# A change to a kernel

A Trainium2 kernel in raw Bass. Each change is traced through the code before it is run; then its result is given, and at the end why.

## The inputs

From the reference program:

~~~python
D_MODEL = 1024
BATCH = 1
SEQ = 2048
DEPTH = 1
CHUNK = 64
PLE_DIM = 256
CONV_DIM = 512
CONV_WIDTH = 31
N_HEADS = 8
N_KV_HEADS = 2
HEAD_DIM = 64
ATTN_DIM = N_HEADS * HEAD_DIM
KV_DIM = N_KV_HEADS * HEAD_DIM
GROUP = N_HEADS // N_KV_HEADS
WINDOW = 128
WINDOW_CHUNKS = WINDOW // CHUNK
ROPE_THETA = 10000.0
D_FF = 2816
FFN_CONV_WIDTH = 3
N_BRANCHES = 2
EPS = 1e-6
IN_DIM = 2 * CONV_DIM + ATTN_DIM + 2 * KV_DIM + N_BRANCHES * D_MODEL
kernel_name = "hybrid_conformer_swa_sink_gated_block"
_drawn_inputs = setup_inputs
def setup_inputs(seed: int = 0) -> dict:
    key = jax.random.key(seed)
    ks = jax.random.split(key, 24)
    L, D = DEPTH, D_MODEL
    gain = lambda k, n: 1.0 + _normal(k, (L, n), 0.05)
    return {
        "x": _normal(ks[0], (BATCH, SEQ, D), 1.0),
        "p": _normal(ks[1], (DEPTH, BATCH, SEQ, PLE_DIM), 1.0),
        "positions": (jnp.arange(SEQ, dtype=jnp.int32)[None, :]
                      + jax.random.randint(ks[2], (BATCH, 1), 0, 1024, dtype=jnp.int32)),
        "g_pre_mix": gain(ks[3], D),
        "w_in": _normal(ks[4], (L, D, IN_DIM), D ** -0.5),
        "conv_dw_w": _normal(ks[5], (L, CONV_WIDTH, CONV_DIM), CONV_WIDTH ** -0.5),
        "conv_dw_b": _normal(ks[6], (L, CONV_DIM), 0.02),
        "conv_ln_g": gain(ks[7], CONV_DIM),
        "conv_ln_b": _normal(ks[8], (L, CONV_DIM), 0.02),
        "w_conv_out": _normal(ks[9], (L, CONV_DIM, D), CONV_DIM ** -0.5),
        "attn_sinks": _normal(ks[10], (L, N_HEADS), 1.0),
        "w_attn_out": _normal(ks[11], (L, ATTN_DIM, D), ATTN_DIM ** -0.5),
        "w_out": _normal(ks[12], (L, D, D), D ** -0.5),
        "g_post_mix": gain(ks[13], D),
        "g_pre_ffn": gain(ks[14], D),
        "w_up": _normal(ks[15], (L, D, 2 * D_FF), D ** -0.5),
        "ffn_dw_w": _normal(ks[16], (L, FFN_CONV_WIDTH, D_FF), FFN_CONV_WIDTH ** -0.5),
        "ffn_dw_b": _normal(ks[17], (L, D_FF), 0.02),
        "w_down": _normal(ks[18], (L, D_FF, D), D_FF ** -0.5),
        "g_post_ffn": gain(ks[19], D),
        "w_ple": _normal(ks[20], (L, PLE_DIM, D), PLE_DIM ** -0.5),
        "w_ple_gate": _normal(ks[21], (L, D, D), D ** -0.5),
    }
def setup_inputs(seed=0):
    import zlib
    import numpy as np
    out = dict(_drawn_inputs(seed))
    spreads = {}
    factors = {'conv_ln_b': 3.695, 'attn_sinks': 8.0, 'ffn_dw_b': 5.066}
    for name, (base, spread) in spreads.items():
        noise = np.random.default_rng([zlib.crc32(name.encode()), seed]).standard_normal(out[name].shape)
        drawn = base * np.exp(spread * noise) if base else spread * noise
        out[name] = __import__('jax').numpy.asarray(drawn.astype(out[name].dtype))
    for name, factor in factors.items():
        out[name] = (out[name] * factor).astype(out[name].dtype)
    return out
~~~

## The kernel

This version passes the check below. Parts that the changes do not touch are left out, as marked.

~~~python
from contextlib import ExitStack
import numpy as np
import concourse.bass as bass
from concourse import mybir
F32 = mybir.dt.float32
F32R = mybir.dt.float32r
I32 = mybir.dt.int32
ALU = mybir.AluOpType
ACT = mybir.ActivationFunctionType
AX = mybir.AxisListType
ds = bass.ds
P = 128
D = 1024
# ... lines 14 to 17 left out
KD_ = D // P
# ... lines 19 to 24 left out
PAIRS = HEADS // 2
CH = 64
# ... lines 27 to 29 left out
FB = (0, 8, 16, NF)
FN = 8
PLE = 256
NP = PLE // P
EPS = 1e-6
SCALE = HD ** -0.5
SLOTS = 3
B_GLU = 0
# ... lines 38 to 56 left out
EARLY = 1
EARLY_TILES = 4
# ... lines 59 to 79 left out
ORDER = block_order()
PLACE = {cb: n for n, cb in enumerate(ORDER)}
# ... lines 82 to 86 left out
for _n, (_c, _b) in enumerate(ORDER):
# ... lines 88 to 91 left out
    _loads[_n % SLOTS] += 16 if _fresh else 32
    _stores[_n % SLOTS] += 32 if _fresh else 0
    LOADED.append(_loads[_n % SLOTS])
    STORED.append(_stores[_n % SLOTS])
assert len(ORDER) == NB * CHUNKS and _count == NB
def ple_first_tile(c):
    return EARLY_TILES if c == EARLY else 0
def ple_count(c, j):
    return sum(KD_ - ple_first_tile(i) for i in range(c)) + j + 1 - ple_first_tile(c)
COLS = {}
def _col(name, n):
# ... lines 103 to 109 stand in the diff
def norm_order():
    order = [(X, 0), (LN, 0)]
    for c in range(CHUNKS):
        if c + 1 < CHUNKS:
            order.append((X, c + 1))
# ... lines 115 to 125 left out
LAST_DIRECT = (POST, CHUNKS - 1), (PF, CHUNKS - 1)
# ... lines 127 to 132 left out
TWO_PI = 2 * np.pi
C1 = 6.28125
C2 = float(np.floor((TWO_PI - C1) * 2 ** 20) / 2 ** 20)
C3 = float(np.float32(TWO_PI - C1 - C2))
MAGIC = 1.5 * 2 ** 23
PI_IN = 3.1415925
def build_kernel(nc, x, p, positions, weights, columns, identity, split_weights, ple_early, out):
    with ExitStack() as ctx:
# ... lines 141 to 146 left out
        def sb(name, shape, dt, at=None):
            n = 4 * int(np.prod(shape[1:]))
            return nc.alloc_sbuf_tensor_at(name, shape, dt, offset=region(n) if at is None else at)
        K = 1024
        w_hi = sb("w_hi", [P, SLOTS, 8, P], F32R)
        at = region(SLOTS * 4 * K)
        w_lo = sb("w_lo", [P, SLOTS, 8, P], F32R, at)
        w_stage = sb("w_stage", [P, SLOTS, 8, P], F32, at)
        u_hi = sb("u_hi", [P, KD_, T], F32R)
        u_lo = sb("u_lo", [P, KD_, T], F32R)
        at = region(32 * K)
        ca_hi = sb("ca_hi", [P, KD_, T], F32R, at)
        ca_lo = sb("ca_lo", [P, KD_, T], F32R, at + 16 * K)
        f_hi = sb("f_hi", [P, FN, T], F32R, at)
        f_lo = sb("f_lo", [P, FN, T], F32R, at + 16 * K)
        ple_first = sb("ple_first", [P, 6, T], F32, at + 16 * K)
        ple_rest = sb("ple_rest", [P, 2, T], F32, at + 8 * K)
        at = region(32 * K)
# ... lines 165 to 167 left out
        at = region(16 * K)
        gate_a = sb("gate_a", [P, KD_, T], F32, at)
        acc = sb("acc", [P, KD_, T], F32, at)
        at = region(4 * (NC * (HALO + T) + NC * T))
# ... lines 172 to 182 left out
        at = region(2 * K)
        v_feat = sb("v_feat", [P, T], F32, at)
        r_last = sb("r_last", [P, T], F32, at)
        at = region(8 * K)
# ... lines 187 to 191 left out
        at = region(4 * K)
        sin_t = sb("sin_t", [P, T], F32, at)
        cos_t = sb("cos_t", [P, T], F32, at + 2 * K)
        trig = sb("trig", [P, 2, T], F32, at)
        at = region(4 * K)
# ... lines 197 to 201 left out
        at = region(4 * K)
# ... lines 203 to 206 left out
        at = region(6 * K)
        angle = sb("angle", [P, T], F32, at)
        turns = sb("turns", [P, T], F32, at + 2 * K)
        pos_i = sb("pos_i", [P, T], I32, at + 4 * K)
        at = region(4 * K)
# ... lines 212 to 214 left out
        p_feat = sb("p_feat", [P, NP, T], F32, at)
        u_tmp = sb("u_tmp", [P, 2, T], F32, at)
        at = region(2 * K)
# ... lines 218 to 221 left out
        r_row = sb("r_row", [P, T], F32)
        ident = sb("ident", [P, P], F32)
        ones = sb("ones", [P, P], F32)
# ... lines 225 to 230 stand in the diff
        s_m = sb("s_m", [P, 2 * PAIRS], F32, at + 32 * 1)
        s_neg = sb("s_neg", [P, 2 * PAIRS], F32, at + 32 * 2)
        s_sink = sb("s_sink", [P, 2 * PAIRS], F32, at + 32 * 3)
# ... lines 234 to 236 left out
        ps = ctx.enter_context(nc.psum_tensor("ps", [P, 8, T], F32))
        BC = 7
        GLU_BANK = (1, 3), (0, 2), (1, 3), (4, 5)
        XS = 5
        EARLY_BANK = 1, 0, 2, XS
# ... lines 242 to 254 left out
        def column(name, i=0):
            first, n = COLS[name]
            return col[:, first + i:first + i + 1]
        def column_range(name):
            first, n = COLS[name]
            return col[:, first:first + n]
        def ffn_weight(k):
            return column_range("ffn_w").rearrange("p (t k) -> p t k", k=3)[:, :, k]
        def four(ap):
            return ap.rearrange("p (t n) -> p t n", t=TT)
        def sum_bank(kind, c):
# ... lines 266 to 271 stand in the diff
            q = t // 8
            return B_UP[q] + 2 * (t - FB[q])
        def up_bank(t):
# ... lines 275 to 289 left out
        ident_loaded = sem("ident_loaded")
        const_loaded, xh_loaded, pos_loaded, p_loaded, out_stored = map(
            sem, ("const_loaded", "xh_loaded", "pos_loaded", "p_loaded", "out_stored"))
        x_loaded = [sem(f"x_loaded_{t}") for t in range(TT)]
        w_loaded = [sem(f"w_loaded_{i}") for i in range(SLOTS)]
        w_stored = [sem(f"w_stored_{i}") for i in range(SLOTS)]
        setup = sem("setup")
        block_done = sem("block_done")
        w_hi_ready = sem("w_hi_ready")
        w_lo_ready = sem("w_lo_ready")
        u_scaled, u_hi_ready, u_lo_ready = map(sem, ("u_scaled", "u_hi_ready", "u_lo_ready"))
        row_root, row_square, row_step, bc_ready, s_hi_ready, s_lo_ready = map(
            sem, ("row_root", "row_square", "row_step", "bc_ready", "s_hi_ready", "s_lo_ready"))
        sq_ready, ss_added, ss_zeroed, ssum_done = map(sem, ("sq_ready", "ss_added", "ss_zeroed", "ssum_done"))
        trig_step, trig_ready, trig_done = map(sem, ("trig_step", "trig_ready", "trig_done"))
        glu_sig, glu_done, halo_in, halo_out, conv_tap = map(sem, ("glu_sig", "glu_done", "halo_in", "halo_out", "conv_tap"))
        rope_swapped, rope_step, rope_done, k_halo, v_out, vt_done, v_step, v_ready = map(
            sem, ("rope_swapped", "rope_step", "rope_done", "k_halo", "v_out", "vt_done", "v_step", "v_ready"))
        qk_done, sm_step, sm_ready, exp_done, pn_step, pn_ready, t_done, pt_ready, \
            pv_done, ao_hi, ao_lo, gate_a_ready = map(sem, (
                "qk_done", "sm_step", "sm_ready", "exp_done", "pn_step", "pn_ready",
                "t_done", "pt_ready", "pv_done", "ao_hi", "ao_lo", "gate_a_ready"))
        ln_summed, mean_ready, ln_centred, ln_scaled, silu_ready, c_hi, c_lo = map(
            sem, ("ln_summed", "mean_ready", "ln_centred", "ln_scaled", "silu_ready", "c_hi", "c_lo"))
        gate_b_ready, part_a_ready, merged, yt_ready, y_hi_ready, y_lo_ready, y2_out = map(
            sem, ("gate_b_ready", "part_a_ready", "merged", "yt_ready", "y_hi_ready", "y_lo_ready", "y2_out"))
        mid_step, h_mid, u2_ready, u2_hi, u2_lo = map(sem, ("mid_step", "h_mid", "u2_ready", "u2_hi", "u2_lo"))
        r_ready, gate_scaled, val_scaled = map(sem, ("r_ready", "gate_scaled", "val_scaled"))
        halo_kept, edge_step, edge_ready, tap0_ready, tap1_done, conv3_done, gelu_ready, ft_ready, f_hi_ready, f_lo_ready = map(
            sem, ("halo_kept", "edge_step", "edge_ready", "tap0_ready", "tap1_done", "conv3_done", "gelu_ready", "ft_ready",
                  "f_hi_ready", "f_lo_ready"))
        dn_first, dn_acc, dn_tile, p_hi, p_lo = map(
# ... lines 322 to 330 stand in the diff
        @block.sync
        def _(sp):
            def load_x(c, k):
                sp.dma_start(x_in[:, 2 * k:2 * k + 2], x[c, :, 2 * k:2 * k + 2]).then_inc(x_loaded[k], 16)
            def load_h(c, k):
                sp.dma_start(h[:, 2 * k:2 * k + 2], x[c, :, 2 * k:2 * k + 2]).then_inc(xh_loaded, 16)
            def load_positions(c):
                sp.dma_start(pos_i[:, :], positions[0:1, ds(c * T, T)].broadcast_to([P, T])).then_inc(pos_loaded, 16)
            def load_block(n):
                b = ORDER[n][1]
                slot = n % SLOTS
                if n >= SLOTS:
                    sp.wait_ge(block_done, n - SLOTS + 1)
                    if FRESH[n - SLOTS]:
                        sp.wait_ge(w_stored[slot], STORED[n - SLOTS])
                if FRESH[n]:
                    sp.dma_start(w_stage[:, slot].rearrange("p k n -> p (k n)"), weights[b]).then_inc(w_loaded[slot], 16)
                else:
                    sp.dma_start(w_hi[:, slot].bitcast(F32).rearrange("p k n -> p (k n)"),
                                 split_weights[b, 0]).then_inc(w_loaded[slot], 16)
                    sp.dma_start(w_lo[:, slot].bitcast(F32).rearrange("p k n -> p (k n)"),
                                 split_weights[b, 1]).then_inc(w_loaded[slot], 16)
            def store_block(n):
                b = ORDER[n][1]
                slot = n % SLOTS
                sp.wait_ge(w_lo_ready, FRESH[n])
                sp.dma_start(split_weights[b, 0],
                             w_hi[:, slot].bitcast(F32).rearrange("p k n -> p (k n)")).then_inc(w_stored[slot], 16)
                sp.dma_start(split_weights[b, 1],
# ... lines 360 to 367 stand in the diff
                    store_block(n - (SLOTS - 1))
                rows_with = (GB_BLOCK[7], AT_BLOCK[3], CV_BLOCK[0], CV_BLOCK[1]) if c == 0 else range(B_MRG + 9, B_MRG + 9 + TT)
                if c + 1 < CHUNKS and b in rows_with:
                    sp.wait_ge(silu_ready, (c + 1) * NC)
                    load_x(c + 1, rows_with.index(b))
                if c and 0 <= b - (B_MRG + 2) < TT:
                    sp.wait_ge(out_stored, c * 16 * KD_)
                    load_h(c, b - (B_MRG + 2))
                if c + 1 == CHUNKS and b == B_WO:
                    sp.wait_ge(c_lo, CHUNKS * NC)
                    sp.dma_start(p_feat[:, :, :], p[c]).then_inc(p_loaded, 16)
                if b == B_UP[0] + SLOTS + 3:
                    sp.wait_ge(u2_lo, c * KD_ + KD_)
                    sp.dma_start(p_feat[:, :, :], p[c]).then_inc(p_loaded, 16)
                    if c + 1 < CHUNKS:
                        load_positions(c + 1)
                if n >= SLOTS and ORDER[n - SLOTS] == (EARLY, B_DN[2] + 5):
# ... lines 385 to 391 stand in the diff
                        load_h(0, 2 * (n - PLACE[1, B_GLU + 1]) + k)
                if n == SLOTS - 1:
                    load_positions(0)
                    sp.dma_start(ident[:, :], identity).then_inc(ident_loaded, 16)
                    store_block(0)
        @block.gpsimd
        def _(pool):
            for n in range(len(ORDER)):
                if FRESH[n]:
                    slot = n % SLOTS
                    pool.wait_ge(w_loaded[slot], LOADED[n])
                    nc.gpsimd.tensor_copy(w_hi[:, slot], w_stage[:, slot]).then_inc(w_hi_ready, 1)
                    pool.wait_ge(w_hi_ready, FRESH[n])
                    for k in range(0, 8, 2):
                        last = nc.gpsimd.tensor_tensor(w_lo[:, slot, k:k + 2], w_stage[:, slot, k:k + 2],
# ... lines 407 to 409 left out
        def _(act):
            copy = nc.scalar.activation
            act.wait_ge(setup, SETUPS)
            def done(c, b):
                act.wait_ge(block_done, PLACE[c, b] + 1)
            def square(kind, c, j, src, slot):
                q = SQ_AT[kind, c] + j
                act.wait_ge(ss_added, q + 1)
                copy(sq[:, slot], src, ACT.Square).then_inc(sq_ready, 1)
            def sum_round(kind, c):
                count = NC if kind == LN else KD_ - 1 if (kind, c) in LAST_DIRECT else KD_
                act.wait_ge(ss_added, SQ_AT[kind, c] + count + 2)
                copy(s_hi[:, :], ssum[:, :], ACT.Copy).then_inc(s_hi_ready, 1)
            def mean_round(c):
                act.wait_ge(ln_summed, (c + 1) * (NC - 1))
                copy(s_hi[:, :], ssum[:, :], ACT.Copy).then_inc(mean_hi, 1)
            def sum_root(kind, c, count):
# ... lines 427 to 433 stand in the diff
            def x_squares(c, first, end):
                for j in range(first, end):
                    act.wait_ge(x_loaded[j // 2], (c + 1) * 16)
                    square(X, c, j, x_in[:, j], j % 2)
            def x_norm(c):
                x_squares(c, 0, KD_)
                sum_root(X, c, D)
            def u_tile(c, f):
                if c and f == 0:
                    done(c - 1, GB_BLOCK[KD_ - 1])
                act.wait_ge(u_scaled, c * KD_ + f + 1)
                copy(u_hi[:, f], scaled(c, f), ACT.Copy).then_inc(u_hi_ready, 1)
            def glu_gate(c, j):
                done(c, B_GLU + 2 * j + 1)
                if j >= 2:
                    act.wait_ge(glu_done, c * NC + j - 1)
# ... lines 450 to 455 stand in the diff
            def rope_swap(c, j):
                done(c, B_QKV + j)
                if j >= 2:
                    act.wait_ge(rope_done, c * (PAIRS + 1) + j - 1)
                for q in range(4):
                    last = copy(rope_b[32 * q:32 * q + 32, j % 2], ps[32 * (q ^ 1):32 * (q ^ 1) + 32, qk_bank(c, j)],
                                ACT.Copy)
                last.then_inc(rope_swapped, 1)
            def value_out(c):
                done(c, B_QKV + PAIRS + 1)
                copy(v_feat[:, :], ps[:, V_BANK], ACT.Copy).then_inc(v_out, 1)
            def value_rows(c):
# ... lines 468 to 470 left out
                copy(v_odd[:, :, :], v_new, ACT.Copy).then_inc(v_step, 1)
                act.wait_ge(v_step, c + 1)
                copy(v_even[0:CH, 0:TT], v_new[0:CH], ACT.Copy)
                copy(v_even[CH:P, 1:TT + 1], v_new[CH:P], ACT.Copy).then_inc(v_ready, 1)
# ... lines 475 to 537 left out
            def out_copy(c, j):
                copy(acc[:, j], ps[:, WO_BANK[j]], ACT.Copy).then_inc(y2_out, 1)
# ... lines 540 to 542 left out
            def u2_tile(c, j):
                act.wait_ge(u2_ready, c * KD_ + j + 1)
                copy(y_hi[:, j], u2_tmp[:, j % 2], ACT.Copy).then_inc(u2_hi, 1)
            def h_split(c, j):
                act.wait_ge(h_mid, c * KD_ + j + 1)
                copy(y_hi[:, j], h[:, j], ACT.Identity, bias=0.0, scale=column("g_pre_ffn", j)).then_inc(u2_hi, 1)
            def up(c, t):
# ... lines 550 to 554 left out
                copy(g_conv[:, t % 2], ps[:, up_bank(t)[0]], ACT.Identity, bias=column("ffn_b", t),
                     scale=column("ffn_w", 3 * t + 2)).then_inc(tap0_ready, 1)
                act.wait_ge(conv3_done, 2 * item)
                copy(g_act[:, t % 2], g_conv[:, t % 2], ACT.Gelu_apprx_tanh).then_inc(gelu_ready, 1)
            def up_round(c, t):
# ... lines 560 to 562 left out
                copy(f_hi[:, t % 8], f_tmp[:, t % 2], ACT.Copy).then_inc(f_hi_ready, 1)
            def first_down(c):
                for j in range(KD_):
                    done(c, dn_done(0, j))
                    copy(acc[:, j], ps[:, dn_bank(0, j)], ACT.Copy).then_inc(dn_first, 1)
            def h3_tile(c, j):
# ... lines 569 to 576 stand in the diff
                    act.wait_ge(early_done, j + 1)
                else:
                    done(EARLY, B_WP)
                copy(h[:, KD_ - EARLY_TILES + j], ps[:, EARLY_BANK[j]], ACT.Copy).then_inc(early_out, 1)
            def ple_evict(c, j):
# ... lines 582 to 585 left out
                copy(ple_tile(c, j), ps[:, ple_bank(c, j)], ACT.Copy).then_inc(ple_out, 1)
            def ple_gate(c, j):
                done(c, B_PG + max(j, 3))
                if j >= 2:
                    act.wait_ge(ple_mul, c * KD_ + j - 1)
                copy(ple_sg[:, j % 2], ps[:, PG_BANK[j]], ACT.Sigmoid).then_inc(ple_sig, 1)
            warm_root()
            for k in range(TT):
# ... lines 594 to 606 stand in the diff
                glu_gate(0, j)
            sines(0)
            for j in range(PAIRS + 1):
                rope_swap(0, j)
# ... lines 611 to 757 left out
        def _(pe):
            pe.wait_ge(setup, SETUPS)
            def ready(c, b):
                n = PLACE[c, b]
                if FRESH[n]:
                    pe.wait_ge(w_lo_ready, FRESH[n])
                else:
                    pe.wait_ge(w_loaded[n % SLOTS], LOADED[n])
            def product(bank, c, b, kk, hi, lo, start, stop):
                slot = PLACE[c, b] % SLOTS
# ... lines 768 to 770 left out
            def rounded_there(c, b):
                pe.wait_ge(w_hi_ready, FRESH[PLACE[c, b]])
            def by_rounded(bank, c, b, kk, hi, lo, start):
                slot = PLACE[c, b] % SLOTS
                nc.tensor.matmul(bank, w_hi[:, slot, kk], hi, start=start, stop=False)
                nc.tensor.matmul(bank, w_hi[:, slot, kk], lo, start=False, stop=False)
            def by_remainder(bank, c, b, kk, hi, stop):
                return nc.tensor.matmul(bank, w_lo[:, PLACE[c, b] % SLOTS, kk], hi, start=False, stop=stop)
            def full_block(c, b, bank, hi, lo, between=None, at=4):
                if FRESH[PLACE[c, b]]:
                    rounded_there(c, b)
                    for k in range(8):
                        if k == at and between is not None:
                            between()
                        by_rounded(ps[:, bank], c, b, k, hi[:, k], lo[:, k], k == 0)
                    ready(c, b)
                    for k in range(8):
                        last = by_remainder(ps[:, bank], c, b, k, hi[:, k], k == 7)
                    last.then_inc(block_done, 1)
                    return
                ready(c, b)
                for k in range(8):
                    if k == at and between is not None:
# ... lines 794 to 800 stand in the diff
                        if 2 * i == n and between is not None:
# ... lines 802 to 820 stand in the diff
                    if k == 4 and between is not None:
                        between()
                    if k % (8 // n) == 0:
                        ready(c, b + k * n // 8)
                    slot, first = PLACE[c, b + k * n // 8] % SLOTS, k * n % 8
                    pe.wait_ge(hi_there, count + k + 1)
                    for o in range(n):
                        nc.tensor.matmul(ps[:, banks[o]], w_hi[:, slot, first + o], hi[:, k], start=(k == 0), stop=False)
                        nc.tensor.matmul(ps[:, banks[o]], w_lo[:, slot, first + o], hi[:, k], start=False, stop=False)
                    pe.wait_ge(lo_there, count + k + 1)
                    for o in range(n):
                        last = nc.tensor.matmul(ps[:, banks[o]], w_hi[:, slot, first + o], lo[:, k], start=False,
                                                stop=(k == 7))
                    if (k + 1) * n % 8 == 0:
                        last.then_inc(block_done, 1)
# ... lines 836 to 838 left out
            def token_sums(kind, c):
                bank = ps[:, sum_bank(kind, c)]
                if summed_in_parts((kind, c)):
# ... lines 842 to 845 left out
                    nc.tensor.matmul(bank, ones_r[:, :], s_lo[:, :], start=False, stop=True).then_inc(ssum_done, 1)
                else:
                    pe.wait_ge(ss_added, SQ_AT[kind, c] + (NC if kind == LN else KD_) + 2)
                    nc.tensor.matmul(bank, ones[:, :], ssum[:, :], start=True, stop=True).then_inc(ssum_done, 1)
# ... lines 850 to 859 left out
            def sums_of_last(kind, c):
                pe.wait_ge(sq_ready, SQ_AT[kind, c] + KD_)
                nc.tensor.matmul(ps[:, BC], ones[:, :], sq[:, (KD_ - 1) % 2], start=False, stop=True).then_inc(ssum_done, 1)
# ... lines 863 to 873 stand in the diff
                if c == 0:
                    pe.wait_ge(ident_loaded, 16)
                pe.wait_ge(v_out, c + 1)
# ... lines 877 to 879 left out
            def scores(c, i):
# ... lines 881 to 883 left out
                for s in range(2):
                    for b in range(2):
                        for g in range(2):
                            rows = ds(CH * g, CH)
# ... lines 888 to 894 left out
            def attend(c, i):
                for n in range(2):
# ... lines 897 to 900 left out
                    full_block(c, B_GA + 2 * i + n, GA_BANK + n, u_hi, u_lo,
                               between=(lambda: value_rows(0)) if c == i == n == 0 else None)
# ... lines 903 to 959 left out
            def conv_outs(c, i):
# ... lines 961 to 973 left out
                for k in range(NC):
                    pe.wait_ge(c_lo, c * NC + k + 1)
                    for n in range(2):
                        bank = ps[:, cv_bank(c, i)[n]]
# ... lines 978 to 1008 left out
            def down(c, q, between=None):
                count = FB[q + 1] - FB[q]
# ... lines 1011 to 1043 left out
                for j in range(2 if paired else 0, KD_):
# ... lines 1045 to 1047 left out
                    if c == 0 and count == 8:
                        full_block(c, B_DN[q] + j, dn_bank(q, j), f_hi, f_lo)
                        continue
                    for k in range(count):
                        if (count * j + k) % 8 == 0:
                            ready(c, B_DN[q] + (count * j + k) // 8)
                        at, last = part(j, k)
                        if at % 8 == 7:
                            last.then_inc(block_done, 1)
                        elif k == count - 1:
                            last.then_inc(dn_tile, 1)
            def early_tiles():
# ... lines 1060 to 1073 stand in the diff
                    if k == NP - 1:
                        last.then_inc(early_done if j + 1 < EARLY_TILES else block_done, 1)
            def ple_tiles(c, first, end, between=None):
                for j in range(first, end):
                    if j % 4 == 0:
                        ready(c, B_WP + j // 4)
                    if j - 2 >= ple_first_tile(c):
                        pe.wait_ge(ple_out, ple_count(c, j - 2))
                    for k in range(NP):
                        last = product(ps[:, ple_bank(c, j)], c, B_WP + j // 4, (NP * j + k) % 8, f_hi[:, FN - NP + k],
                                       f_lo[:, FN - NP + k], k == 0, k == NP - 1)
# ... lines 1085 to 1095 left out
            for j in range(NC):
                pe.wait_ge(early_out, (1, 3, 3, 4)[j])
                glu_pair(0, j)
            queries_keys(0)
            for c in range(CHUNKS):
# ... lines 1101 to 1134 left out
                for j in range(4, KD_):
                    if c and more and WO_BANK[j] == XS:
                        pe.wait_ge(row_step, 2 * SUM_AT[X, c + 1] + 1)
                    full_block(c, B_WO + j, WO_BANK[j], y_hi, y_lo,
                               at=6,
                               between=(lambda: sums_but_last(POST, c)) if not more and j == KD_ - 1 else None)
# ... lines 1141 to 1194 left out
                by_tile(c, B_PG, PG_BANK[0:4], y_hi, y_lo, h3_hi, h3_lo, c * KD_,
                        between=(lambda: value_rows(c + 1)) if more else None)
# ... lines 1197 to 1210 left out
        def _(dve):
            V = nc.vector
            dve.sem_inc(ss_added, 2)
            V.memset(ones[:, :], 1.0).then_inc(setup, 1)
            V.memset(prev_bias[:, :], -1e30).then_inc(setup, 1)
            V.memset(kT[:, :], 0.0).then_inc(setup, 1)
            V.memset(v_even[:, :, :], 0.0).then_inc(setup, 1)
# ... lines 1218 to 1223 stand in the diff
                dve.wait_ge(block_done, PLACE[c, b] + 1)
            def sum_rest(kind, c):
                dve.wait_ge(s_hi_ready, PART_AT[kind, c] + 1)
                V.tensor_tensor(s_lo[:, :], ssum[:, :], s_hi[:, :].bitcast(F32), ALU.subtract).then_inc(s_lo_ready, 1)
            def token_norm(kind, c, count):
                at = SUM_AT[kind, c]
                if rounded_with_root((kind, c)):
                    sum_rest(kind, c)
                dve.wait_ge(ssum_done, at + 1)
                if (kind, c) in LAST_DIRECT:
                    dve.sem_inc(ss_added, 1)
                dve.wait_ge(row_root, at + 1)
                step, there = ssum[:, :], r_row[:, :] if kind == X else ps[:, BC]
                if (kind, c) == (X, 0):
                    step = there = ps[:, FIRST_ROOT]
                V.tensor_scalar(step, ps[:, sum_bank(kind, c)], -0.5 / count, -0.5 * EPS, ALU.mult, ALU.add).then_inc(row_step, 1)
                dve.wait_ge(row_step, 2 * at + 1)
                dve.wait_ge(row_square, at + 1)
                V.tensor_tensor(step, step, sq[:, 0], ALU.mult).then_inc(row_step, 1)
                dve.wait_ge(row_step, 2 * at + 2)
                V.scalar_tensor_tensor(there, step, 1.5, r_row[:, :], ALU.add, ALU.mult).then_inc(bc_ready, 1)
                dve.wait_ge(bc_ready, at + 1)
            def zero_sum():
                V.memset(ssum[:, :], 0.0).then_inc(ss_zeroed, 1)
            def add_square(kind, c, j):
# ... lines 1249 to 1252 left out
                V.tensor_tensor(ssum[:, :], ssum[:, :], sq[:, j % 2], ALU.add).then_inc(ss_added, 1)
# ... lines 1254 to 1260 left out
            def square_pair(k):
                dve.wait_ge(x_loaded[k], 16)
                V.tensor_tensor(h[:, TT + k], x_in[:, 2 * k + 1], x_in[:, 2 * k + 1], ALU.mult).then_inc(x_odd, 1)
                dve.wait_ge(x_odd, k + 1)
                dve.wait_ge(x_even, k + 1)
                V.tensor_tensor(h[:, k], h[:, k], h[:, TT + k], ALU.add).then_inc(x_pair, 1)
            def u_tile(c, f):
                V.scalar_tensor_tensor(scaled(c, f), x_in[:, f], column("g_pre_mix", f),
                                       r_row[:, :] if c else ps[:, FIRST_ROOT], ALU.mult, ALU.mult).then_inc(u_scaled, 1)
            def u_rest(c, f):
                dve.wait_ge(u_hi_ready, c * KD_ + f + 1)
                V.tensor_tensor(u_lo[:, f], scaled(c, f), u_hi[:, f].bitcast(F32), ALU.subtract).then_inc(u_lo_ready, 1)
            def u_pair(c, f):
                for n in (f, f + 1):
                    if n >= 2:
                        dve.wait_ge(u_lo_ready, c * KD_ + n - 1)
                    u_tile(c, n)
# ... lines 1278 to 1280 left out
            def trig_link(ins):
                trig_steps[0] += 1
                ins.then_inc(trig_step, 1)
                dve.wait_ge(trig_step, trig_steps[0])
            def angle_start(c):
                dve.wait_ge(pos_loaded, c * 16 + 16)
                trig_link(V.tensor_copy(angle[:, :], pos_i[:, :]))
# ... lines 1288 to 1303 stand in the diff
            conv_chunk = [0]
            def tap(j):
                t = next_tap[j]
# ... lines 1307 to 1309 left out
                first, last, bank = next((f, l, b) for f, (l, b) in zip((0,) + tuple(r[0] + 1 for r in runs), runs) if t <= l)
                dst = ps[:, bank] if t < last else conv_acc[:, j]
                old = ps[:, bank] if t > first else conv_acc[:, j]
                if t == 0:
                    if j >= 2:
                        dve.wait_ge(conv_tap, last_tap[j - 2])
                    V.tensor_scalar(dst, src, column("conv_w", j * TAPS), column("conv_b", j),
                                    ALU.mult, ALU.add).then_inc(conv_tap, 1)
                else:
                    dve.wait_ge(conv_tap, max(last_tap[j], last_tap[j - 2]) if j >= 2 and t == first else last_tap[j])
                    V.scalar_tensor_tensor(dst, src, column("conv_w", t + j * TAPS), old, ALU.mult,
                                           ALU.add).then_inc(conv_tap, 1)
                tapped[0] += 1
                last_tap[j] = tapped[0]
            def taps(n):
                for _ in range(n):
                    pair = (0, 1) if next_tap[1] < TAPS else (2, 3)
                    j = min(pair, key=lambda j: next_tap[j])
                    if next_tap[j] < TAPS:
                        tap(j)
# ... lines 1330 to 1372 left out
            def score_maxima(c, i):
                scores = ps[:, SC:SC + 2].rearrange("p g (n k) -> p (g n) k", k=P)
                dve.wait_ge(qk_done, c * SUB // 2 + i + 1)
                if c == 0 and i == 0:
                    for g in range(2):
                        first = scores[:, 4 * g:4 * g + 2, CH:]
                        last = V.tensor_tensor(first, first, prev_bias[:, :].unsqueeze(1).broadcast_to([P, 2, CH]), ALU.add)
                    sm_link(last)
                sm_link(V.tensor_reduce(s_max[:, :], scores, AX.X, ALU.max))
                sm_link(V.scalar_tensor_tensor(s_m[:, :], s_max[:, :], SCALE, column_range("sinks"), ALU.mult, ALU.max))
                V.tensor_tensor(s_sink[:, :], column_range("sinks"), s_m[:, :], ALU.subtract)
# ... lines 1384 to 1463 left out
            def merge_conv(i):
                done(0, CV_BLOCK[i])
                banks = cv_bank(0, i)
# ... lines 1467 to 1543 left out
            def add_down(c, q, j):
# ... lines 1545 to 1548 left out
                if q == 2 and j % 4 != 3 and not (j == 0 and c + 1 == CHUNKS):
                    tiles = [t for t in range(KD_) if t % 4 != 3]
                    dve.wait_ge(dn_tile, c * len(tiles) + tiles.index(j) + (1 if c + 1 < CHUNKS else 0))
                else:
                    done(c, dn_done(q, j))
                V.tensor_tensor(acc[:, j], acc[:, j], ps[:, dn_bank(q, j)], ALU.add).then_inc(dn_acc, 1)
# ... lines 1555 to 1562 left out
            def ple_add(c, j):
                item = c * KD_ + j + 1
                dve.wait_ge(ple_sig, item)
                if j < ple_first_tile(c):
                    dve.wait_ge(early_loaded, 16)
# ... lines 1568 to 1571 left out
                V.tensor_tensor(ple_t[:, j % 2], ple_tile(c, j), ple_sg[:, j % 2], ALU.mult).then_inc(ple_mul, 1)
                dve.wait_ge(ple_mul, item)
                V.tensor_tensor(h[:, j], h[:, j], ple_t[:, j % 2], ALU.add).then_inc(out_ready, 1)
            zero_sum()
# ... lines 1576 to 1583 stand in the diff
            angle_start(0)
            glu(0, 0)
            dve.wait_ge(glu_done, 1)
            dve.wait_ge(early_out, EARLY_TILES)
            for t in range(12):
                tap(0)
            glu(0, 1)
            dve.wait_ge(glu_done, 2)
# ... lines 1592 to 1606 stand in the diff
                for i in range(SUB // 2):
                    attend(c, i)
                if c == 0:
                    dve.wait_ge(gate_a_ready, KD_)
                    taps(14)
# ... lines 1612 to 1782 left out
    return np.take(w, order, axis=axis)
def weight_stream(w_in, w_conv_out, w_attn_out, w_out, w_up, w_down, w_ple, w_ple_gate):
    tiles = []
    w_attn_out = across_groups(w_attn_out, 0)
    def column_of(w, n, rows=None):
        tiles.extend(_tiles(w, rows or range(w.shape[0] // P), [n] * (len(rows) if rows else w.shape[0] // P)))
    def by_tile(w, columns):
        for k in range(8):
            for n in columns:
                tiles.extend(_tiles(w, [k], [n]))
# ... lines 1793 to 1798 left out
    first = 2 * NC
# ... lines 1800 to 1833 left out
def column_array(g_pre_mix, conv_dw_w, conv_dw_b, conv_ln_g, conv_ln_b, g_post_mix, g_pre_ffn, ffn_dw_w, ffn_dw_b,
# ... lines 1835 to 1837 left out
    def taps(w):
        return w.T.reshape(-1, P, w.shape[0]).transpose(1, 0, 2).reshape(P, -1)
    half = HD // 2
    inv_freq = (10000.0 ** (-np.arange(half) / half)).astype(np.float32)
    sign = np.where(np.arange(P) % HD < half, -1.0, 1.0).astype(np.float32)
    parts = {
        "g_pre_mix": cols(g_pre_mix), "conv_w": taps(conv_dw_w), "conv_b": cols(conv_dw_b), "ln_g": cols(conv_ln_g),
        "ln_b": cols(conv_ln_b), "g_post_mix": cols(g_post_mix), "g_pre_ffn": cols(g_pre_ffn), "ffn_w": taps(ffn_dw_w),
        "ffn_b": cols(ffn_dw_b), "g_post_ffn": cols(g_post_ffn),
# ... lines 1847 to 1853 stand in the diff
    return np.ascontiguousarray(rows.reshape(CHUNKS, T, -1, P).transpose(0, 3, 2, 1))
def kernel(x, p, positions, g_pre_mix, w_in, conv_dw_w, conv_dw_b, conv_ln_g, conv_ln_b, w_conv_out, attn_sinks,
           w_attn_out, w_out, g_post_mix, g_pre_ffn, w_up, ffn_dw_w, ffn_dw_b, w_down, g_post_ffn, w_ple, w_ple_gate):
    import concourse.bacc as bacc
    from concourse.bass_utils import run_bass_kernel_spmd
    n = {k: np.asarray(v) for k, v in locals().items() if k not in ("bacc", "run_bass_kernel_spmd")}
    arrays = {
        "x": by_chunk(n["x"][0]),
        "p": by_chunk(n["p"][0, 0]),
        "positions": np.ascontiguousarray(n["positions"]),
# ... lines 1864 to 1879 left out
~~~

## The check

Each version is built for the chip and then run in the instruction-level simulator with its race detector on. The run must end, and the outputs must be finite and agree with the reference within bounds. A version can fail by a data race, a semaphore race, a deadlock, NaN or inf, wrong values, a read of memory that it has not written, or a refusal by the build. The simulator fills memory that was never written with NaN and refuses most reads of bytes that still belong to an earlier tile.

## Change 1, to the kernel above

~~~diff
--- before.py
+++ after.py
@@ -103,7 +103,7 @@
     COLS[name] = sum(w for _, w in COLS.values()), n
 for _name, _n in (("g_pre_mix", KD_), ("conv_w", NC * TAPS), ("conv_b", NC), ("ln_g", NC), ("ln_b", NC),
                   ("g_post_mix", KD_), ("g_pre_ffn", KD_), ("ffn_w", NF * 3), ("ffn_b", NF), ("g_post_ffn", KD_),
-                  ("sinks", 2 * PAIRS), ("inv_freq", 1), ("sin_sign", 1), ("half_pi", 1), ("eps", 1)):
+                  ("sinks", 2 * PAIRS), ("inv_freq", 1), ("sin_sign", 1), ("half_pi", 1)):
     _col(_name, _n)
 NCOL = sum(w for _, w in COLS.values())
 X, LN, POST, PRE, PF = range(5)
@@ -225,6 +225,7 @@
         ones_r = sb("ones_r", [P, P], F32R)
         col = sb("col", [P, NCOL], F32)
         prev_bias = sb("prev_bias", [P, CH], F32)
+        eps_col = sb("eps_col", [P, 1], F32)
         warmed = sb("warmed", [P, 1], F32)
         at = region(32 * 7)
         s_max = sb("s_max", [P, 2 * PAIRS], F32, at)
@@ -266,6 +267,8 @@
             return BC if kind != X else 6 if c == 1 else XS
         def scaled(c, f):
             return u_tmp[:, f % 2] if c else ps[:, FIRST_U[f % 2]]
+        def turned_by(c):
+            return trig[:, 0] if c else ps[:, GLU_BANK[2][0]]
         def sem(name):
             return ctx.enter_context(nc.semaphore(name))
         def up_block(t):
@@ -322,9 +325,11 @@
             sem, ("dn_first", "dn_acc", "dn_tile", "p_hi", "p_lo"))
         h3_step, h3_mid, h3_hi, h3_lo, ple_done, ple_out, ple_sig, ple_mul, out_ready = map(
             sem, ("h3_step", "h3_mid", "h3_hi", "h3_lo", "ple_done", "ple_out", "ple_sig", "ple_mul", "out_ready"))
-        SETUPS = 7
-        early_p, early_hi, early_lo, early_done, early_out, early_stored, early_loaded = map(
-            sem, ("early_p", "early_hi", "early_lo", "early_done", "early_out", "early_stored", "early_loaded"))
+        SETUPS = 8
+        early_p = [sem(f"early_p_{k}") for k in range(NP)]
+        angle_size = sem("angle_size")
+        early_hi, early_lo, early_done, early_out, early_stored, early_loaded = map(
+            sem, ("early_hi", "early_lo", "early_done", "early_out", "early_stored", "early_loaded"))
         x_even, x_odd, x_pair = map(sem, ("x_even", "x_odd", "x_pair"))
         ones_rounded, mean_hi, mean_lo = map(sem, ("ones_rounded", "mean_hi", "mean_lo"))
         block = ctx.enter_context(nc.Block())
@@ -360,8 +365,10 @@
                              w_lo[:, slot].bitcast(F32).rearrange("p k n -> p (k n)")).then_inc(w_stored[slot], 16)
             for t in range(TT):
                 load_x(0, t)
+            load_block(0)
+            for k in range(NP):
+                sp.dma_start(p_feat[:, k], p[EARLY, :, k]).then_inc(early_p[k], 16)
             sp.dma_start(col[:, :], columns).then_inc(const_loaded, 16)
-            sp.dma_start(p_feat[:, :, :], p[EARLY]).then_inc(early_p, 16)
             for n in range(len(ORDER)):
                 c, b = ORDER[n]
                 if n >= SLOTS and FRESH[n - (SLOTS - 1)]:
@@ -385,7 +392,8 @@
                     sp.wait_ge(early_stored, 16)
                     sp.wait_ge(block_done, n - SLOTS + 1)
                     sp.dma_start(ple_first[:, 0:EARLY_TILES].rearrange("p j t -> p (j t)"), ple_early).then_inc(early_loaded, 16)
-                load_block(n)
+                if n:
+                    load_block(n)
                 if 0 <= n - PLACE[1, B_GLU + 1] < TT // 2:
                     sp.wait_ge(y_lo_ready, KD_)
                     for k in range(2):
@@ -427,7 +435,7 @@
                 if rounded_with_root((kind, c)):
                     sum_round(kind, c)
                 act.wait_ge(ssum_done, SUM_AT[kind, c] + 1)
-                copy(r_row[:, :], ps[:, sum_bank(kind, c)], ACT.Abs_reciprocal_sqrt, bias=column("eps"),
+                copy(r_row[:, :], ps[:, sum_bank(kind, c)], ACT.Abs_reciprocal_sqrt, bias=eps_col[:, :],
                      scale=1.0 / count).then_inc(row_root, 1)
                 act.wait_ge(row_root, SUM_AT[kind, c] + 1)
                 copy(sq[:, 0], r_row[:, :], ACT.Square).then_inc(row_square, 1)
@@ -450,6 +458,10 @@
                 copy(glu_sg[:, j % 2], ps[:, GLU_BANK[j][1]], ACT.Sigmoid).then_inc(glu_sig, 1)
             def sines(c):
                 act.wait_ge(trig_ready, c * 2 + 1)
+                if c == 0:
+                    act.wait_ge(trig_ready, 2)
+                    copy(trig[:, 1], turned_by(0), ACT.Abs).then_inc(angle_size, 1)
+                    act.wait_ge(angle_size, 1)
                 copy(cos_t[:, :], trig[:, 1], ACT.Sin, bias=column("half_pi"), scale=-1.0).then_inc(trig_done, 1)
                 act.wait_ge(trig_ready, c * 2 + 2)
                 copy(sin_t[:, :], trig[:, 0], ACT.Sin, scale=column("sin_sign")).then_inc(trig_done, 1)
@@ -569,8 +581,8 @@
                 act.wait_ge(h3_mid, c * KD_ + j + 1)
                 copy(y_hi[:, j], h[:, j], ACT.Copy).then_inc(h3_hi, 1)
             def early_round():
-                act.wait_ge(early_p, 16)
                 for k in range(NP):
+                    act.wait_ge(early_p[k], 16)
                     copy(f_hi[:, FN - NP + k], p_feat[:, k], ACT.Copy).then_inc(early_hi, 1)
             def early_evict(j):
                 if j + 1 < EARLY_TILES:
@@ -594,13 +606,12 @@
                 act.wait_ge(x_loaded[k], 16)
                 copy(h[:, k], x_in[:, 2 * k], ACT.Square).then_inc(x_even, 1)
             early_round()
+            sum_root(X, 0, D)
             act.wait_ge(const_loaded, 16)
-            sum_root(X, 0, D)
-            u_tile(0, 0)
-            for f in range(1, KD_):
+            for f in range(KD_):
                 u_tile(0, f)
-                if f <= EARLY_TILES:
-                    early_evict(f - 1)
+                for j in (((0,), (1,), (), (2,), (3,)) + ((),) * 3)[f]:
+                    early_evict(j)
             act.wait_ge(early_out, EARLY_TILES)
             act.dma_start(ple_early, h[:, KD_ - EARLY_TILES:].rearrange("p j t -> p (j t)")).then_inc(early_stored, 16)
             for j in range(NC):
@@ -794,7 +805,7 @@
                         between()
                     last = product(ps[:, bank], c, b, k, hi[:, k], lo[:, k], k == 0, k == 7)
                 last.then_inc(block_done, 1)
-            def by_tile(c, b, banks, hi, lo, hi_there, lo_there, count, between=None):
+            def by_tile(c, b, banks, hi, lo, hi_there, lo_there, count, between=None, run=8):
                 n = len(banks)
                 if FRESH[PLACE[c, b]]:
                     for i in range(n):
@@ -802,19 +813,21 @@
                             between()
                         ks = range(i * 8 // n, (i + 1) * 8 // n)
                         rounded_there(c, b + i)
-                        for k in ks:
-                            first = k * n % 8
-                            slot = PLACE[c, b + i] % SLOTS
-                            pe.wait_ge(hi_there, count + k + 1)
-                            for o in range(n):
-                                nc.tensor.matmul(ps[:, banks[o]], w_hi[:, slot, first + o], hi[:, k], start=(k == 0), stop=False)
-                            pe.wait_ge(lo_there, count + k + 1)
-                            for o in range(n):
-                                nc.tensor.matmul(ps[:, banks[o]], w_hi[:, slot, first + o], lo[:, k], start=False, stop=False)
-                        ready(c, b + i)
-                        for k in ks:
-                            for o in range(n):
-                                last = by_remainder(ps[:, banks[o]], c, b + i, k * n % 8 + o, hi[:, k], k == 7)
+                        for at in ks[::run]:
+                            rows = range(at, min(at + run, ks[-1] + 1))
+                            for k in rows:
+                                first = k * n % 8
+                                slot = PLACE[c, b + i] % SLOTS
+                                pe.wait_ge(hi_there, count + k + 1)
+                                for o in range(n):
+                                    nc.tensor.matmul(ps[:, banks[o]], w_hi[:, slot, first + o], hi[:, k], start=(k == 0), stop=False)
+                                pe.wait_ge(lo_there, count + k + 1)
+                                for o in range(n):
+                                    nc.tensor.matmul(ps[:, banks[o]], w_hi[:, slot, first + o], lo[:, k], start=False, stop=False)
+                            ready(c, b + i)
+                            for k in rows:
+                                for o in range(n):
+                                    last = by_remainder(ps[:, banks[o]], c, b + i, k * n % 8 + o, hi[:, k], k == 7)
                         last.then_inc(block_done, 1)
                     return
                 for k in range(8):
@@ -863,11 +876,13 @@
             def glu_pair(c, j, between=None):
                 if j == 2:
                     pe.wait_ge(glu_done, c * NC + 1)
-                by_tile(c, B_GLU + 2 * j, GLU_BANK[j], u_hi, u_lo, u_hi_ready, u_lo_ready, c * KD_, between)
+                by_tile(c, B_GLU + 2 * j, GLU_BANK[j], u_hi, u_lo, u_hi_ready, u_lo_ready, c * KD_, between, run=2 if c == j == 0 else 8)
             def queries_keys(c):
                 for j in range(PAIRS + 1):
                     if c == 0:
                         pe.wait_ge(glu_done, (2, 2, 3, 3, 4)[j])
+                    if c == 0 and j == 2:
+                        pe.wait_ge(trig_done, 2)
                     full_block(c, B_QKV + j, qk_bank(c, j), u_hi, u_lo)
                 full_block(c, B_QKV + PAIRS + 1, V_BANK, u_hi, u_lo)
             def value_rows(c):
@@ -1060,14 +1075,17 @@
                 slot = PLACE[EARLY, B_WP] % SLOTS
                 tiles = [(j, k, ps[:, EARLY_BANK[j]]) for j in range(EARLY_TILES) for k in range(NP)]
                 rounded_there(EARLY, B_WP)
-                pe.wait_ge(early_hi, NP)
-                for j, k, bank in tiles:
-                    if EARLY_BANK[j] == XS:
+                for group in (range(EARLY_TILES - 1), (EARLY_TILES - 1,)):
+                    if EARLY_TILES - 1 in group:
                         pe.wait_ge(row_step, 2 * SUM_AT[X, 0] + 1)
-                    nc.tensor.matmul(bank, w_hi[:, slot, NP * j + k], f_hi[:, FN - NP + k], start=k == 0, stop=False)
-                pe.wait_ge(early_lo, NP)
-                for j, k, bank in tiles:
-                    nc.tensor.matmul(bank, w_hi[:, slot, NP * j + k], f_lo[:, FN - NP + k], start=False, stop=False)
+                    for k in range(NP):
+                        pe.wait_ge(early_hi, k + 1)
+                        for j in group:
+                            nc.tensor.matmul(ps[:, EARLY_BANK[j]], w_hi[:, slot, NP * j + k], f_hi[:, FN - NP + k], start=k == 0, stop=False)
+                    for k in range(NP):
+                        pe.wait_ge(early_lo, k + 1)
+                        for j in group:
+                            nc.tensor.matmul(ps[:, EARLY_BANK[j]], w_hi[:, slot, NP * j + k], f_lo[:, FN - NP + k], start=False, stop=False)
                 ready(EARLY, B_WP)
                 for j, k, bank in tiles:
                     last = by_remainder(bank, EARLY, B_WP, NP * j + k, f_hi[:, FN - NP + k], k == NP - 1)
@@ -1218,6 +1236,7 @@
             V.memset(conv_halo[:, :, :], 0.0).then_inc(setup, 1)
             V.memset(ffn_halo[:, :, :], 0.0).then_inc(setup, 1)
             V.memset(s_den[:, :, :], 0.0).then_inc(setup, 1)
+            V.memset(eps_col[:, :], EPS).then_inc(setup, 1)
             dve.wait_ge(setup, SETUPS)
             V.tensor_copy(ones_r[:, :], ones[:, :]).then_inc(ones_rounded, 1)
             def done(c, b):
@@ -1288,16 +1307,22 @@
                 trig_link(V.tensor_scalar(angle[:, :], angle[:, :], column("inv_freq"), None, ALU.mult))
                 trig_link(V.tensor_scalar(turns[:, :], angle[:, :], float(1 / TWO_PI), None, ALU.mult))
                 trig_link(V.tensor_scalar(turns[:, :], turns[:, :], MAGIC, -MAGIC, ALU.add, ALU.add))
-            def angle_rest():
-                r = trig[:, 0]
+            def angle_rest(c):
+                r = turned_by(c)
                 trig_link(V.scalar_tensor_tensor(r, turns[:, :], -C1, angle[:, :], ALU.mult, ALU.add))
                 trig_link(V.scalar_tensor_tensor(r, turns[:, :], -C2, r, ALU.mult, ALU.add))
-                trig_link(V.scalar_tensor_tensor(r, turns[:, :], -C3, r, ALU.mult, ALU.add))
+                last = V.scalar_tensor_tensor(r, turns[:, :], -C3, r, ALU.mult, ALU.add)
+                if c == 0:
+                    last.then_inc(trig_ready, 1)
+                    dve.wait_ge(trig_ready, 1)
+                    V.tensor_scalar(trig[:, 0], r, PI_IN, -PI_IN, ALU.min, ALU.max).then_inc(trig_ready, 1)
+                    return
+                trig_link(last)
                 V.scalar_tensor_tensor(trig[:, 1], r, -1.0, r, ALU.mult, ALU.max).then_inc(trig_ready, 1)
                 V.tensor_scalar(r, r, PI_IN, -PI_IN, ALU.min, ALU.max).then_inc(trig_ready, 1)
             def angles(c):
                 angle_start(c)
-                angle_rest()
+                angle_rest(c)
             tapped = [0]
             last_tap = [0] * NC
             next_tap = [0] * NC
@@ -1576,8 +1601,8 @@
             for k in range(TT):
                 square_pair(k)
             early_rest()
+            token_norm(X, 0, D)
             dve.wait_ge(const_loaded, 16)
-            token_norm(X, 0, D)
             for f in range(0, KD_, 2):
                 u_pair(0, f)
             glu_halo(0)
@@ -1592,15 +1617,16 @@
             taps(12)
             glu(0, 2)
             taps(12)
-            angle_rest()
+            angle_rest(0)
             glu(0, 3)
             glu_keep(0)
             key_halo(0)
             taps(8)
             for j in range(PAIRS):
                 rope(0, j)
-                taps(4 if j + 1 < PAIRS else 6)
+                taps(4)
             rope(0, PAIRS)
+            taps(2)
             for c in range(CHUNKS):
                 more = c + 1 < CHUNKS
                 score_maxima(c, 0)
@@ -1847,7 +1873,6 @@
         "sinks": np.repeat(np.repeat(attn_sinks.reshape(2, 1, 2, 2), 2, axis=1).reshape(8, 2).T, CH, axis=0),
         "inv_freq": np.tile(inv_freq, P // half)[:, None], "sin_sign": sign[:, None],
         "half_pi": np.full((P, 1), np.pi / 2, np.float32),
-        "eps": np.full((P, 1), EPS, np.float32),
     }
     return np.ascontiguousarray(np.concatenate([parts[n] for n in COLS], axis=1))
 def by_chunk(rows):
~~~

### Trace

1. Hunks in order.
- `COLS` and `column_array` lose "eps". `eps_col` [P,1] is added, with a setup memset, and `SETUPS` goes 7 to 8.
- `turned_by(0)` is PSUM bank `GLU_BANK[2][0]` = 1; later chunks keep `trig[:, 0]`.
- `early_p` becomes two semaphores, and `angle_size` is new.
- SP issues `load_block(0)` early, then two p loads, then the columns. The loop skips n = 0.
- `sum_root` reads `eps_col`; `sines(0)` makes the absolute value; `early_round` waits per tile.
- ACT and DVE take the first norm before `const_loaded`, and the evictions move.
- `by_tile` gains `run`; `glu_pair(0,0)` uses 2. `queries_keys(0)` adds a `trig_done` wait at j = 2.
- `early_tiles` is regrouped. `angle_rest(c)` is split by chunk. Two taps move behind `rope(0, PAIRS)`.

2. Setup count. DVE memsets that increment `setup` are ones, prev_bias, kT, v_even, conv_halo, ffn_halo and s_den, which is 7. `eps_col` makes 8. ACT and PE wait for `SETUPS` = 8, so the bias is written before any root. It is an fp32 [P,1] SBUF bias, legal on ScalarE. The name leaves both `COLS` and `parts`, so the concatenation still matches. SBUF growth is one small column.

3. Does anything read `col` before its load now? `warm_root()` already stood before the old `const_loaded` wait. `sum_root` no longer reads `col`. The printed `token_norm` lines use immediates, `ssum`, `r_row`, `sq` and PSUM. DVE waits for `const_loaded` 16 before `u_pair(0, 0)` reads `g_pre_mix`. ACT waits before its first `u_tile`, hence before `half_pi` and `sin_sign`. The suspicion closes at those two waits.

4. SP loads. `load_block(0)` has n < `SLOTS`, so it waits for nothing and fills `w_stage` slot 0 once; `if n:` prevents a second increment of `w_loaded[0]`. The p views `p_feat[:, k]` and `p[EARLY, :, k]` are both [P,T]. Each has its own semaphore, with one DMA reaching 16, so no completion of the other can fill a count. ACT waits for `early_p[0]`, then `early_p[1]`.

5. `early_tiles`, with banks (1, 0, 2, 5). The first group is j = 0,1,2 and needs no wait for bank 5. Group (3,) waits for `row_step` >= 2*SUM_AT[X,0]+1 before bank 5, as before. Each bank receives k=0 with start=True, then k=1, then the low parts, then `by_remainder`. No two tiles share a bank, so no start clears another sum. `early_hi` and `early_lo` reach 1 and 2 in tile order. Increments remain three of `early_done` and one of `block_done`.

6. Do the evictions deadlock? The tuple gives tile 0 at f=0, tile 1 at f=1, none at f=2, tile 2 at f=3, tile 3 at f=4, none after. Tile 0 waits for `early_done` 1, which needs `early_lo` 2 and the first `row_step`. DVE gives both before or during `token_norm`, and ACT has already issued `sum_root`. PE does not need `u_hi` for these tiles. DVE may stall in `u_pair` until ACT passes the eviction, but PE does not need that DVE progress. `h[:, 4]` is overwritten only after `u_scaled` 1, behind all the `square_pair` reads on DVE. No cycle.

7. `by_tile` with n=2 and run=2. i=0 has ks 0..3, rows {0,1} then {2,3}; i=1 has ks 4..7, rows {4,5} then {6,7}. Indices `k * n % 8 + o` cover 0..7 in each block. Start is at k=0, stop at k=7, and `block_done` comes once per block. `ready` waits for `w_lo`, which Pool makes without PE. With run=8 the slice yields one group as before.

8. Bank 1 as scratch. `glu_pair(0,2)` fills banks 1 and 3, and `glu(0,2)` precedes `angle_rest(0)` on DVE, with twelve taps between. DVE writes r with three fp32 operations, each having at most one PSUM tensor input. The first two are linked by `trig_step`; the third increments `trig_ready` to 1 and DVE waits for it. The clamp to `trig[:, 0]` raises it to 2.

9. Who else could touch bank 1 meanwhile? ACT waits for `trig_ready` 2, so its `Abs` cannot meet DVE there. The Trainium skill's PSUM page makes simultaneous accesses to one bank and quadrant a collision; this wait excludes it. PE products j=0 and j=1 start after `glu_done` 2, so they could not use bank 1, which pair 2 held. From j=2 PE waits for `trig_done` 2, after `Abs`, cosine and sine. Pair 3 uses banks 4 and 5.

10. Trig values. `Abs(r)` goes to `trig[:, 1]`, the same bytes as `cos_t`; the `angle_size` wait orders it before the in-place cosine. The sine uses clamped r in `trig[:, 0]`. Both match the old arithmetic. `trig_ready` is still 2 per chunk, and `trig_steps` follows calls, so the missing link breaks no printed count. ACT reaches `sines(0)` after its four gates; gate 3 needs PE pair 3 and `glu_done` 2, neither behind the new PE wait. DVE runs `angle_rest(0)` before `glu(0,3)`. No cycle.

11. Tap schedule. The old total is 12+12+12+8+(4+4+4+6) = 62, two tiles of 31 taps. The new total is 12+12+12+8+16+2 = 62. The last two are tap 30 of tiles 0 and 1, now after `rope(0,4)`. Could PE, released by that rope, write a bank that they still read? Their banks in `runs`, `SC`, `GA_BANK` and the waits in `scores` and `attend` are left out. A clash cannot be derived from the printed lines; this remains the open risk. Within DVE, `conv_tap` waits still order the chain.

12. Weighing. No printed line yields a failure. The riskiest new access whose closing lines can be seen is bank 1, closed by `trig_ready` 2 for ACT and `trig_done` 2 for PE. The two moved taps keep a possible race alive through hidden bank choices. The forecast is that the version passes.

Verdict before the run: it passes the check (chance of passing: 71 in 100).

### Result

The version passed the check.

## Why change 1 passed

A near version failed with a data race:

~~~text
PsumBankConflict: PSUM bank conflict (core 0): Activation READ(ps) and the earlier DVE READ(ps) both use PSUM bank 1, partitions 0-31, and nothing orders them: the earlier instruction is DVE instruction #87 and engine Activation is only synchronized with DVE instructions through #86.
[cut]
~~~

From that version to this one:

~~~diff
--- before.py
+++ after.py
@@ -460,4 +460,5 @@
                 act.wait_ge(trig_ready, c * 2 + 1)
                 if c == 0:
+                    act.wait_ge(trig_ready, 2)
                     copy(trig[:, 1], turned_by(0), ACT.Abs).then_inc(angle_size, 1)
                     act.wait_ge(angle_size, 1)
~~~

The easiest place to break is PSUM bank 1, which chunk 0 now uses for the reduced angle through `turned_by(0)`. DVE's third operation makes `trig_ready` 1. DVE then reads the same bank again in `V.tensor_scalar(trig[:, 0], r, PI_IN, -PI_IN, ALU.min, ALU.max)`, which makes `trig_ready` 2.

Without the added line, ACT holds only `act.wait_ge(trig_ready, c * 2 + 1)`, that is 1. That orders its `ACT.Abs` after the write of r but not after the clamp's read. The message fits: Activation is synchronized through DVE #86 and conflicts with the read in #87, on bank 1. Likely #86 is the third operation, #87 the clamp and the Activation read the `Abs`; the message prints no source lines.

The passing version adds `act.wait_ge(trig_ready, 2)` before `Abs`, so both reads cannot overlap. The one added line separates the two versions.

The rule comes from the message and the Trainium skill's PSUM page: two different engines may not access one bank and quadrant together, reads against reads included. The page reports an error and mostly wrong data for colliding readers on trn2. The near version's effect on a chip is not run.

The trace in hindsight. The forecast was right. Steps 8 and 9 decided it: the third operation gives 1, the clamp gives 2, and ACT waits for 2 before reading bank 1. Step 9's claim about products j=0 and j=1 infers their banks, since `qk_bank` is left out. Step 11 left tap banks open for the same reason; its 62 taps before and after recount correctly. The pass settles both doubts for the simulator's race detector only. Step 3 also could not see the body of `warm_root()`.

To carry over. When a scratch value moves from SBUF to a PSUM bank, check that the other engine's wait covers the first engine's last read of that bank, unless that read itself waits for the other engine's access, not only the write of the value.
